# A change to a kernel

A Trainium2 kernel in Tile. Each change is traced through the code before it is run; then its result is given, and at the end why.

## The inputs

From the reference program:

~~~python
D_MODEL = 1024
BATCH = 1
SEQ = 128
DEPTH = 2
DEC_BATCH = 1
DEC_SEQ = 512
PAST_LEN = 128
GRID_W = 64
EPS = 1e-6
MLA_HEADS = 8
MLA_NOPE = 64
MLA_ROPE = 32
MLA_QK = MLA_NOPE + MLA_ROPE
MLA_V = 64
MLA_Q_RANK = 384
MLA_KV_RANK = 256
MLA_WIDTH = MLA_HEADS * MLA_V
ROPE_THETA = 10000.0
ATTN_BLOCK = 128
GDN_HEADS = 4
GDN_DK = 128
GDN_DV = 128
GDN_KW = GDN_HEADS * GDN_DK
GDN_VW = GDN_HEADS * GDN_DV
GDN_CHUNK = 64
CONV_W = 5
CM_GROUPS = 4
CM_CHUNK = 128
CM_WIDTH = 512
CM_GW = CM_WIDTH // CM_GROUPS
N_BRANCH = 3
BRANCH_W = 512
SPLIT_SIZES = (MLA_Q_RANK, MLA_KV_RANK, MLA_ROPE, MLA_WIDTH,
               2 * GDN_KW + GDN_VW, 2 * GDN_HEADS, 2 * GDN_HEADS, GDN_VW,
               CM_WIDTH, CM_WIDTH, CM_WIDTH, N_BRANCH * D_MODEL)
D_IN = sum(SPLIT_SIZES)
kernel_name = "hybrid_mla_gdn_chunkmlp_prefix_diffusion_step"
~~~

The reference program's inputs, by name, type and shape:

~~~text
x_prompt: float32 [1, 128, 1024]
x_sample: float32 [1, 512, 1024]
cache_ckv: float32 [1, 2, 128, 256]
cache_krope: float32 [1, 2, 128, 32]
state_gdn: float32 [1, 2, 2, 4, 128, 128]
c: float32 [1, 1024]
c_ctx: float32 [1024]
norm_g: float32 [2, 1024]
w_mod: float32 [2, 1024, 3072]
b_mod: float32 [2, 3072]
w_in: float32 [2, 1024, 7856]
q_a_norm: float32 [2, 384]
w_uq: float32 [2, 384, 768]
kv_a_norm: float32 [2, 256]
w_ukv: float32 [2, 256, 1024]
q_norm: float32 [2, 96]
k_norm: float32 [2, 96]
conv_w: float32 [2, 5, 1536]
a_log: float32 [2, 2, 4]
dt_bias: float32 [2, 2, 4]
gdn_onorm: float32 [2, 128]
cm_ln_g: float32 [2, 512]
cm_ln_b: float32 [2, 512]
w_s: float32 [2, 4, 128, 128]
b_s: float32 [2, 4, 128]
w_branch: float32 [2, 3, 512, 1024]
w_o: float32 [2, 1024, 1024]
~~~

## The kernel

This version passes the check below. Parts that the changes do not touch are left out, as marked.

~~~python
from contextlib import ExitStack
import concourse.bass as bass
import concourse.tile as tile
from concourse import mybir
from concourse._compat import with_exitstack
F32 = mybir.dt.float32
F32R = mybir.dt.float32r
I32 = mybir.dt.int32
AF = mybir.ActivationFunctionType
ALU = mybir.AluOpType
AX = mybir.AxisListType
PSUM = bass.MemoryType.PSUM
P = 128
NT = 640
NL = 512
HF = 320
KM = 8
DEPTH = 2
NB = {"G": 13, "V": 3, "qkv": 8, "C": 5, "D": 6, "ld": 1, "th": 4, "iv": 7, "Q": 8, "R": 12, "raw": 3, "hi": 3, "lo": 3}
EPS = 1e-6
HP = 100000
QK_SCALE = 96.0 ** -0.5
GELU_C = 0.7978845608028654
GELU_A = 0.044715
B_CQ, B_CKV, B_ZA, B_QKV, B_ZB, B_CU, B_CV, B_ZC, B_GL = 0, 3, 5, 9, 21, 25, 29, 33, 37
BLOCK_COLS = (
    [128 * j for j in range(3)]
    + [384 + 128 * j for j in range(2)]
    + [672 + 128 * j for j in range(4)]
    + [1184 + 128 * j for j in range(12)]
    + [2736 + 128 * j for j in range(4)]
# ... lines 32 to 39 left out
def trunk_kernel(ctx: ExitStack, tc: tile.TileContext, a, o, depth=DEPTH, dump=None):
    nc = tc.nc
    V, S, G, PE = nc.vector, nc.scalar, nc.gpsimd, nc.tensor
    const = ctx.enter_context(tc.tile_pool(name="const", bufs=1))
    lay = ctx.enter_context(tc.tile_pool(name="lay", bufs=2))
    sb = ctx.enter_context(tc.tile_pool(name="sb", bufs=2))
    ps = ctx.enter_context(tc.tile_pool(name="ps", bufs=2, space=PSUM))
    uid = [0]
    def T(shape, tag, dt=F32, bufs=None, pool=None):
        uid[0] += 1
        kw = {} if bufs is None else {"bufs": bufs}
        return (pool or sb).tile(shape, dt, tag=tag, name=f"{tag}_{uid[0]}", **kw)
    def pdense():
        return T([P, 512], "dn", pool=ps, bufs=2)
    def pnorm():
        return T([P, 512], "p2", pool=ps, bufs=2)
    def p1():
        return T([P, 512], "mm", pool=ps, bufs=2)
    def p2():
        return T([P, 1024], "p2", pool=ps, bufs=2)
    def X(tag, shape, dt=F32):
        return T(shape, tag, dt, bufs=NB[tag])
    def rsqrt(v, y, w):
        V.tensor_scalar(w.bitcast(I32), v.bitcast(I32), 1, None, ALU.logical_shift_right)
        V.tensor_scalar(y.bitcast(I32), w.bitcast(I32), -1.0, float(0x5F3759DF), ALU.mult, ALU.add)
        for _ in range(3):
            V.tensor_tensor(w, v, y, ALU.mult)
            V.scalar_tensor_tensor(w, w, -0.5, y, ALU.mult, ALU.mult)
            V.scalar_tensor_tensor(y, w, 1.5, y, ALU.add, ALU.mult)
        return y
    def R(shape):
        return X("R", shape)
    def dbg(name, t):
        if dump and name in dump:
            nc.sync.dma_start(dump[name], t)
    def cload(name, shape):
        t = T(shape, "c_" + name, pool=const)
        nc.sync.dma_start(t, a[name])
        return t
    cc = cload("cc", [P, KM, 2])
    sel = cload("sel", [P, 2])
    ident = cload("ident", [P, P])
    dram = ctx.enter_context(tc.tile_pool(name="dram", bufs=1, space=bass.MemoryType.DRAM))
# ... lines 83 to 85 left out
    LE, GE, GT, LT, ONE = range(5)
    m01 = T([P, 2], "c_m01", pool=const)
# ... lines 88 to 94 left out
    cth = T([P, KM, 2], "c_cth", pool=const)
    S.activation(cth, cc, AF.Tanh, scale=0.5)
    V.scalar_tensor_tensor(cth, cth, 1.0, cc, ALU.add, ALU.mult)
    V.tensor_scalar(s32[:, :, 0:2], cth, 0.5, None, ALU.mult)
    def wload(src):
        w = X("raw", [P, 512])
        nc.sync.dma_start(w[:, 0 : src.shape[1]], src)
        return w
    def split_w(w, hi, lo):
        S.copy(hi, w)
        V.tensor_tensor(lo, w, hi, ALU.subtract)
    def wsplit(src, m=P):
        n = src.shape[1]
        w, hi, lo = wload(src), X("hi", [P, 512], F32R), X("lo", [P, 512], F32R)
        with tc.high_priority(HP):
            split_w(w[:, 0:n], hi[:, 0:n], lo[:, 0:n])
        return [(hi[:, c : c + m], lo[:, c : c + m]) for c in range(0, n, m)]
    def mm3(out, ah, al, bh, bl, start, stop):
        PE.matmul(out, ah, bh, start=start, stop=False)
        PE.matmul(out, ah, bl, start=False, stop=False)
        PE.matmul(out, al, bh, start=False, stop=stop)
    def dense(wk, xh, xl, evac, m=P):
        for hf in range(2):
            acc = pdense()
            cs = slice(hf * HF, hf * HF + HF)
            for k, (wh, wl) in enumerate(wk):
                mm3(acc[0:m, 0:HF], wh, wl, xh[k][:, cs], xl[k][:, cs], k == 0, k == len(wk) - 1)
            with tc.high_priority(HP):
                evac(acc[0:m, 0:HF], hf * HF, hf * HF + HF)
    class Mod:
        def __init__(self, l):
            self.l = l
            self.bm = T([P, 24], "bmod", pool=lay)
            nc.sync.dma_start(self.bm, a["b_mod"][l])
            self.ng = T([P, KM], "normg", pool=lay)
            nc.sync.dma_start(self.ng, a["norm_g"][l])
            self.raw = T([P, 24, 2], "mod", pool=lay)
            self.todo = None
            self.sc = T([P, KM, 2], "scale", pool=lay)
            self.gate = T([P, KM, 2], "gate", pool=lay)
        def block(self, j, tag):
            acc = p2()
            for hf in range(2):
                w = X(tag, [P, 4, P])
                nc.sync.dma_start(w, a["w_mod"][self.l, j, hf])
                for q in range(4):
                    PE.matmul(acc[32 * q : 32 * q + 32, 0:P], s32[:, 4 * hf + q, :], w[:, q, :], start=(hf == 0), stop=(hf == 1), tile_position=(0, 32 * q))
            rows = T([P, P], "mrow", bufs=2)
            S.copy(rows, acc[:, 0:P])
            self.flush()
            self.todo = (j, rows)
        def flush(self):
            if self.todo is None:
                return
            (j, rows), self.todo = self.todo, None
            pm = p1()
            PE.matmul(pm[:, 0:2], rows, sel, start=True, stop=True)
            m = self.raw[:, j, :]
            S.activation(m, pm[:, 0:2], AF.Identity, bias=self.bm[:, j : j + 1])
            k = j % 8
            if j // 8 == 1:
                V.tensor_scalar(self.sc[:, k, :], m, 1.0, self.ng[:, k : k + 1], ALU.add, ALU.mult)
            if j // 8 == 2:
                V.tensor_scalar(self.gate[:, k, :], m, 0.25, None, ALU.mult)
    STREAMS = ((0, NL, 0), (NL, NT, 1))
    def norm_add(k):
        if k == 0:
            nsum[0] = X("C", [P, NT])
        sq = nsum[0] if k == 0 else X("C", [P, NT])
        S.activation(sq, xt[k], AF.Square)
        if 0 < k < KM - 1:
            V.tensor_tensor(nsum[0], nsum[0], sq, ALU.add)
        return sq
    def norm_end(sq):
        pn = pnorm()
        for t in range(5):
            for n, s_ in enumerate((nsum[0], sq)):
                PE.matmul(pn[:, 8 * t : 8 * t + 1], s_[:, t * P : (t + 1) * P], masks[:, ONE, 0:1], start=(n == 0), stop=(n == 1))
        var, rstd = R([P, 5]), R([P, 5])
        V.tensor_scalar(var, pn[:, 0:40].rearrange("p (a b) -> p a b", b=8)[:, :, 0], 1.0 / 1024, EPS, ALU.mult, ALU.add)
        rsqrt(var, rstd, R([P, 5]))
        prs = p2()
        for t in range(5):
            PE.matmul(prs[:, t * P : (t + 1) * P], rstd[:, t : t + 1].broadcast_to([P, P]), ident, start=True, stop=True)
        rs = X("C", [P, NT])
        S.copy(rs, prs[:, 0:NT])
        return rs
    def make_h(rs, md, k):
        n, full = X("qkv", [P, NT]), X("qkv", [P, NT])
        hi = T([P, NT], f"hh{k}", F32R, bufs=1)
        lo = T([P, NT], f"hl{k}", F32R, bufs=1)
        V.tensor_tensor(n, xt[k], rs, ALU.mult)
        for c0, c1, s in STREAMS:
            S.activation(full[:, c0:c1], n[:, c0:c1], AF.Identity, scale=md.sc[:, k, s : s + 1], bias=md.raw[:, k, s : s + 1])
        S.copy(hi, full)
        V.tensor_tensor(lo, full, hi, ALU.subtract)
        return hi, lo
    def tanh2(psrc, tag="th"):
        t = X("th", [P, HF])
        S.activation(t, psrc, AF.Tanh, scale=0.5)
        return t
    def split2(f):
        hi = X("qkv", [P, NT], F32R)
        S.copy(hi, f)
        lo = X("qkv", [P, NT], F32R)
        V.tensor_tensor(lo, f, hi, ALU.subtract)
        return hi, lo
    def spill(t):
        uid[0] += 1
        d_ = dram.tile([P, NT], F32, tag=f"sp{uid[0]}", name=f"sp{uid[0]}")
        nc.sync.dma_start(d_, t)
        return d_
    mods = []
    nsum = [None]
    def layer(l, md, hh, hl, fill):
        K = Kern()
        def lvec(name, shape, src=None):
            t = T(shape, "l_" + name, pool=lay)
            nc.sync.dma_start(t, a[name][l] if src is None else src)
            return t
        def win(b, evac):
            dense(wsplit(a["w_in"][l, b, 0]) + wsplit(a["w_in"][l, b, 1]), hh, hl, evac)
        smallT = X("C", [48, NT])
        dense(wsplit(a["w_small"][l], 48), hh, hl, lambda acc, c0, c1: V.tensor_copy(smallT[:, c0:c1], acc), m=48)
        pt = p1()
# ... lines 220 to 232 left out
        ya = T([P, 5, 8], "g_ya", bufs=1)
        S.activation(ya, xa, AF.Abs)
        S.activation(ya, ya, AF.Exp, scale=-1.0)
# ... lines 236 to 241 left out
        acc = T([P, 5, 8], "g_acc", bufs=1)
# ... lines 243 to 259 left out
        E = T([P, 5, 5, 8], "g_E", bufs=1)
# ... lines 261 to 272 left out
            def evac(acc, c0, c1):
                if c0 == 0:
                    S.copy(buf[:, 2:322], acc)
                else:
                    S.copy(buf[:, 322:514], acc[:, 0:192])
                    S.copy(buf[:, 518:646], acc[:, 192:320])
# ... lines 279 to 287 left out
        brB = []
        def qkv_head(h):
            out = []
            for j in (h, 4 + h, 8 + h):
                t = X("qkv", [P, 5, P])
                conv_block(j, (t[:, 0:4, :], t[:, 4, :]))
                out.append(t)
            return out
        def gdn_head(h, qT, kT, vT):
# ... lines 297 to 325 left out
            for d in range(2):
                V.tensor_tensor(res[:, d, :], E[:, 2 + d, :, 4 * d + h], rk, ALU.mult)
                V.tensor_tensor(br_[:, d, :], beta[:, :, 4 * d + h], rk, ALU.mult)
                V.tensor_tensor(br2[:, d, :], br_[:, d, :], rk, ALU.mult)
                V.tensor_tensor(res[:, d, :], res[:, d, :], br_[:, d, :], ALU.mult)
            pv = p2()
            for t in range(5):
                PE.transpose(pv[:, t * P : (t + 1) * P], vT[:, t, :], ident)
            vt = X("G", [P, 5, P])
            V.tensor_tensor(vt, pv[:, 0:640].rearrange("p (a b) -> p a b", b=P), ir.unsqueeze(2).broadcast_to([P, 5, P]), ALU.mult)
            at = [X("G", [P, 5, P]), X("G", [P, 5, P])]
            v5 = lambda p_: p_[:, 0:640].rearrange("p (a b) -> p a b", b=P)
            pgq, pgk = p2(), p2()
            for t in range(5):
                PE.matmul(pgq[:, t * P : (t + 1) * P], kT[:, t, :], qT[:, t, :], start=True, stop=True)
# ... lines 341 to 344 left out
            for d in range(2):
                V.tensor_tensor(at[d], at[1], masks[:, (LE, GE)[d], :].unsqueeze(1).broadcast_to([P, 5, P]), ALU.mult)
            yield
            Y = inverse(Bc, br2)
# ... lines 349 to 352 left out
                dbg(f"Yb{l}", Y[1])
            vn = [X("V", [P, 5, P]), X("V", [P, 5, P])]
            z = X("V", [P, 5, P])
            st = []
            for d in range(2):
                s0 = T([P, P], "Q", bufs=NB["Q"])
                nc.sync.dma_start(s0, a["state"][l, d, h])
                st.append(s0)
            zdone = [0] * 5
            def vnew(d, t, rp):
                pvn = p1()
                PE.matmul(pvn[:, 0:P], Y[d][:, t, :], rp, start=True, stop=True)
                S.activation(vn[d][:, t, :], pvn[:, 0:P], AF.Copy, scale=br2[:, d, t : t + 1])
                if t != (3, 0)[d]:
                    vs = T([P, P], "Q", bufs=NB["Q"])
                    V.tensor_scalar(vs, pvn[:, 0:P], res[:, d, t : t + 1], None, ALU.mult)
                    return vs
            def att_out(t, acc_z):
                po = p1()
                PE.matmul(po[:, 0:P], at[0][:, t, :], vn[0][:, t, :], start=True, stop=False)
                PE.matmul(po[:, 0:P], at[1][:, t, :], vn[1][:, t, :], start=False, stop=True)
                if acc_z:
                    V.tensor_tensor(z[:, t, :], po[:, 0:P], z[:, t, :], ALU.add)
                else:
                    V.tensor_copy(z[:, t, :], po[:, 0:P])
            for d in range(2):
                vs = vnew(d, 4, vt[:, 4, :])
                pc = p1()
                PE.matmul(pc[:, 0:P], kt_[:, 4, :], vs, start=True, stop=True)
                sc_ = T([P, P], "Q", bufs=NB["Q"])
                V.tensor_copy(sc_, pc[:, 0:P])
                nc.sync.dma_start(o["new_state"][l, d, h], sc_)
            att_out(4, False)
            for step in range(4):
                for d in range(2):
                    t = step if d == 0 else 3 - step
                    col = 4 * d + h
                    pks = p1()
                    PE.matmul(pks[:, 0:P], kT[:, t, :], st[d], start=True, stop=True)
                    PE.matmul(pks[:, P : 2 * P], qT[:, t, :], st[d], start=True, stop=True)
                    rp = T([P, P], "Q", bufs=NB["Q"])
                    V.scalar_tensor_tensor(rp, pks[:, 0:P], nE[:, d, t, col : col + 1], vt[:, t, :], ALU.mult, ALU.add)
                    if zdone[t] == 0:
                        S.activation(z[:, t, :], pks[:, P : 2 * P], AF.Copy, scale=E[:, d, t, col : col + 1])
                    else:
                        V.scalar_tensor_tensor(z[:, t, :], pks[:, P : 2 * P], E[:, d, t, col : col + 1], z[:, t, :], ALU.mult, ALU.add)
                    vs = vnew(d, t, rp)
                    if step < 3:
                        pkv = p1()
                        PE.matmul(pkv[:, 0:P], kt_[:, t, :], vs, start=True, stop=True)
                        sn = T([P, P], "Q", bufs=NB["Q"])
                        V.scalar_tensor_tensor(sn, st[d], E[:, 4, t, col : col + 1], pkv[:, 0:P], ALU.mult, ALU.add)
                        st[d] = sn
# ... lines 406 to 408 left out
            ssz = T([P, 5], "ssz", bufs=2)
            junk = T([P, P], "Q", bufs=NB["Q"])
            for t in range(5):
                S.activation(junk, z[:, t, :], AF.Square, accum_out=ssz[:, t : t + 1])
            sg = T([P, 5], "sg", bufs=2)
            V.tensor_scalar(sg, r[:, 0, :], 128.0 ** -0.5, None, ALU.mult)
            f = T([P, 5], "fz", bufs=2)
            V.tensor_tensor(f, sg, sg, ALU.mult)
            V.tensor_tensor(f, f, ssz, ALU.mult)
            V.tensor_scalar(f, f, 1.0 / 128, EPS, ALU.mult, ALU.add)
            f = rsqrt(f, R([P, 5]), R([P, 5]))
            V.tensor_tensor(f, f, sg, ALU.mult)
            V.tensor_tensor(z, z, f.unsqueeze(2).broadcast_to([P, 5, P]), ALU.mult)
            if h == 0:
                dbg(f"z{l}", z)
            for t0, t1 in ((0, 4), (4, 5)):
                n = (t1 - t0) * P
                pz = p1()
                for t in range(t0, t1):
                    PE.transpose(pz[:, (t - t0) * P : (t - t0 + 1) * P], z[:, t, :], ident)
                S.activation(z[:, t0:t1, :].rearrange("p a b -> p (a b)"), pz[:, 0:n], AF.Copy, scale=onorm[:, 0:1])
            brB.append(spill(z.rearrange("p a b -> p (a b)")))
        def inverse(B, br2):
            u4 = lambda t_: t_.rearrange("p (d a) b -> p d a b", d=2)
            Br = X("iv", [P, 5, 32])
            for q in range(4):
                qs = slice(32 * q, 32 * q + 32)
                S.copy(Br[qs], B[qs, :, qs])
            B32 = X("iv", [P, 10, 32])
            V.tensor_tensor(u4(B32), Br.unsqueeze(1).broadcast_to([P, 2, 5, 32]), br2.unsqueeze(3).broadcast_to([P, 2, 5, 32]), ALU.mult)
            Bd = X("iv", [P, 10, 16])
            V.tensor_scalar(Bd, B32[:, :, 0:16], m01[:, 0:1], None, ALU.mult)
            V.scalar_tensor_tensor(Bd, B32[:, :, 16:32], m01[:, 1:2], Bd, ALU.mult, ALU.add)
            MIR = [16 * (j // 16) + 15 - j % 16 for j in range(32)]
            B16 = X("iv", [P, 5, 16])
            V.stream_shuffle(B16, Bd[:, 5:10, 15::-1], MIR)
            V.tensor_copy(Bd[:, 5:10], B16)
            Y16 = X("iv", [P, 10, 16])
            S.copy(Y16, i16.unsqueeze(1).broadcast_to([P, 10, 16]))
            for s in range(15):
                n = 15 - s
                sh = X("iv", [P, 10, 16])
                V.stream_shuffle(sh[:, :, 0:n], Bd[:, :, s + 1 : 16], [16 * (j // 16) + s for j in range(32)])
                V.tensor_tensor(sh[:, :, 0:n], sh[:, :, 0:n], Y16[:, :, s : s + 1].broadcast_to([P, 10, n]), ALU.mult)
                V.tensor_tensor(Y16[:, :, s + 1 : 16], Y16[:, :, s + 1 : 16], sh[:, :, 0:n], ALU.subtract)
            Ym = X("iv", [P, 5, 16])
            V.stream_shuffle(Ym, Y16[:, 5:10, 15::-1], MIR)
            Ya = X("iv", [P, 10, 32])
            for c in range(2):
                cs = slice(16 * c, 16 * c + 16)
                S.activation(Ya[:, 0:5, cs], Y16[:, 0:5], AF.Copy, scale=m01[:, c : c + 1])
                V.tensor_scalar(Ya[:, 5:10, cs], Ym, m01[:, c : c + 1], None, ALU.mult)
            YaT = X("iv", [P, 10, 32])
            V.transpose(YaT, Ya)
            Bm = X("iv", [P, 10, 32])
            V.tensor_tensor(u4(Bm), u4(B32), msk16.unsqueeze(2).broadcast_to([P, 2, 5, 32]), ALU.mult)
            pa = p2()
            for u in range(10):
                for q in range(4):
                    qs = slice(32 * q, 32 * q + 32)
                    PE.matmul(pa[qs, 32 * u : 32 * u + 32], Bm[qs, u, :], YaT[qs, u, :], start=True, stop=True, tile_position=(32 * q, 32 * q))
            t1 = X("iv", [P, 10, 32])
            S.copy(t1, pa[:, 0:320].rearrange("p (a b) -> p a b", b=32))
            pb = p2()
            for u in range(10):
                for q in range(4):
                    qs = slice(32 * q, 32 * q + 32)
                    PE.matmul(pb[qs, 32 * u : 32 * u + 32], t1[qs, u, :], Ya[qs, u, :], start=True, stop=True, tile_position=(32 * q, 32 * q))
            Y2 = X("iv", [P, 10, 32])
            V.tensor_tensor(Y2, Ya, pb[:, 0:320].rearrange("p (a b) -> p a b", b=32), ALU.subtract)
            Y2T = X("iv", [P, 10, 32])
            V.transpose(Y2T, Y2)
            V.tensor_tensor(u4(Y2T), u4(Y2T), br2.unsqueeze(3).broadcast_to([P, 2, 5, 32]), ALU.mult)
            Y = [X("G", [P, 5, P]), X("G", [P, 5, P])]
            for d in range(2):
                G.memset(Y[d], 0.0)
            YT = X("iv", [P, 5, 64])
            G.memset(YT, 0.0)
            for q in range(4):
                qs = slice(32 * q, 32 * q + 32)
                S.copy(Y[0][qs, :, qs], Y2[qs, 0:5])
                V.tensor_copy(Y[1][qs, :, qs], Y2[qs, 5:10])
                d = 0 if q < 2 else 1
                c = 32 * (q % 2)
                (S.copy if q % 2 else V.tensor_copy)(YT[qs, :, c : c + 32], Y2T[qs, 5 * d : 5 * d + 5, :])
            pc = p2()
            for t in range(5):
                for b in range(2):
                    a0, a1 = 64 * b, 64 * b + 32
                    s0, s1 = slice(a0, a0 + 32), slice(a1, a1 + 32)
                    cs = slice(32 * t, 32 * t + 32)
                    PE.matmul(pc[s1, cs], B[s0, t, s1], Y2T[s0, t, :], start=True, stop=True, tile_position=(a0, a1))
                    PE.matmul(pc[s0, cs], B[s1, t, s0], Y2T[s1, 5 + t, :], start=True, stop=True, tile_position=(a1, a0))
            t2 = X("iv", [P, 5, 32])
            S.copy(t2, pc[:, 0:160].rearrange("p (a b) -> p a b", b=32))
            pd = p2()
            for t in range(5):
                for b in range(2):
                    a0, a1 = 64 * b, 64 * b + 32
                    s0, s1 = slice(a0, a0 + 32), slice(a1, a1 + 32)
                    cs = slice(32 * t, 32 * t + 32)
                    PE.matmul(pd[s0, cs], t2[s1, t, :], Y2[s1, t, :], start=True, stop=True, tile_position=(a1, a0))
                    PE.matmul(pd[s1, cs], t2[s0, t, :], Y2[s0, 5 + t, :], start=True, stop=True, tile_position=(a0, a1))
            pe = p2()
            for t in range(5):
                cs = slice(32 * t, 32 * t + 32)
                PE.matmul(pe[32:64, cs], Y2[32:64, t, :], t2[32:64, t, :], start=True, stop=True, tile_position=(32, 32))
                PE.matmul(pe[64:96, cs], Y2[64:96, 5 + t, :], t2[64:96, t, :], start=True, stop=True, tile_position=(64, 64))
            v3 = lambda p_, sl: p_[sl, 0:160].rearrange("p (a b) -> p a b", b=32)
            for b in range(2):
# ... lines 519 to 521 left out
            for d, s0, c in ((0, slice(32, 64), 0), (1, slice(64, 96), 32)):
                V.scalar_tensor_tensor(YT[s0, :, c : c + 32], v3(pe, s0), -1.0, br2[s0, d, :].unsqueeze(2).broadcast_to([32, 5, 32]), ALU.mult, ALU.mult)
            lo_, up_ = slice(0, 64), slice(64, 128)
            pf = p2()
            for t in range(5):
                cs = slice(64 * t, 64 * t + 64)
                PE.matmul(pf[up_, cs], B[lo_, t, up_], YT[lo_, t, :], start=True, stop=True, tile_position=(0, 64))
                PE.matmul(pf[lo_, cs], B[up_, t, lo_], YT[up_, t, :], start=True, stop=True, tile_position=(64, 0))
            t3 = X("iv", [P, 5, 64])
            S.copy(t3, pf[:, 0:320].rearrange("p (a b) -> p a b", b=64))
            pg_ = p2()
            for t in range(5):
                cs = slice(64 * t, 64 * t + 64)
                PE.matmul(pg_[lo_, cs], t3[up_, t, :], Y[0][up_, t, up_], start=True, stop=True, tile_position=(64, 0))
                PE.matmul(pg_[up_, cs], t3[lo_, t, :], Y[1][lo_, t, lo_], start=True, stop=True, tile_position=(0, 64))
            V.tensor_scalar(Y[0][lo_, :, up_], pg_[lo_, 0:320].rearrange("p (a b) -> p a b", b=64), -1.0, None, ALU.mult)
            V.tensor_scalar(Y[1][up_, :, lo_], pg_[up_, 0:320].rearrange("p (a b) -> p a b", b=64), -1.0, None, ALU.mult)
            return Y
        def silu_block(b, tag):
            zt = X(tag, [P, NT])
            def evac(acc, c0, c1):
                th = tanh2(acc)
                V.scalar_tensor_tensor(zt[:, c0:c1], th, 1.0, acc, ALU.add, ALU.mult)
            win(b, evac)
            return zt
        def gelu_block(b, tag):
            gt_ = T([P, NT], tag, bufs=1)
            def evac(acc, c0, c1):
                q_ = X("th", [P, HF])
                S.activation(q_, acc, AF.Square)
                V.scalar_tensor_tensor(q_, q_, 1.0 / GELU_A, acc, ALU.add, ALU.mult)
                S.activation(q_, q_, AF.Tanh, scale=GELU_C * GELU_A)
                V.scalar_tensor_tensor(gt_[:, c0:c1], q_, 1.0, acc, ALU.add, ALU.mult)
            win(b, evac)
            return gt_
        wsT = X("C", [P, 4, P])
        nc.sync.dma_start(wsT, a["w_sT"][l])
        bsb = X("C", [P, 512])
        nc.sync.dma_start(bsb, a["b_s"][l].partition_broadcast(P))
        lng = lvec("cm_ln_g", [P, 4])
        lnb = lvec("cm_ln_b", [P, 4])
        prs = pdense()
        PE.matmul(prs, masks[:, ONE, :], wsT.rearrange("p a b -> p (a b)"), start=True, stop=True)
        b2 = X("C", [P, 4, P])
        for q in range(4):
            V.scalar_tensor_tensor(b2[:, q, :], prs[:, q * P : (q + 1) * P], lnb[:, q : q + 1], bsb[:, q * P : (q + 1) * P], ALU.mult, ALU.add)
        lngh = T([P, 4], "lngh", bufs=1)
        V.tensor_scalar(b2, b2, 0.5, None, ALU.mult)
        V.tensor_scalar(lngh, lng, 0.5, None, ALU.mult)
        heads = [qkv_head(0), qkv_head(1)]
        gd = [gdn_head(0, *heads[0])]
        next(gd[0])
        gd.append(gdn_head(1, *heads[1]))
        next(gd[1])
        next(gd[0])
        next(gd[0], None)
        gv = [gelu_block(B_CV + q, f"ya{q}") for q in range(4)]
        heads.append(qkv_head(2))
        gd.append(gdn_head(2, *heads[2]))
        next(gd[2])
        next(gd[1])
        next(gd[1], None)
        vnt = []
        mv = T([P, 5, 2], "mv", bufs=1)
        for t in range(5):
            pt = pdense()
            for q in range(4):
                PE.transpose(pt[:, q * P : (q + 1) * P], gv[q][:, t * P : (t + 1) * P], ident)
            st6 = T([P, 6], "st6", bufs=2)
            V.bn_stats(st6, pt)
            V.bn_aggr(mv[:, t, :], st6)
            vx = X("D", [P, 512])
            S.copy(vx, pt)
            vnt.append(vx)
        lv = R([P, 5])
        V.tensor_scalar(lv, mv[:, :, 1], 4.0 * EPS, None, ALU.add)
        lrs = rsqrt(lv, R([P, 5]), R([P, 5]))
        for t in range(5):
            V.tensor_scalar(vnt[t], vnt[t], mv[:, t, 0:1], lrs[:, t : t + 1], ALU.subtract, ALU.mult)
        cu = [gelu_block(B_CU + q, f"ya{4 + q}") for q in range(4)]
        heads.append(qkv_head(3))
        gd.append(gdn_head(3, *heads[3]))
        next(gd[3])
        next(gd[2])
        next(gd[2], None)
        brC = []
        for q in range(4):
            zc = silu_block(B_ZC + q, "D")
            V.tensor_tensor(cu[q], cu[q], zc, ALU.mult)
            for t0, t1 in ((0, 4), (4, 5)):
                n, cs = t1 - t0, slice(t0 * P, t1 * P)
                psv = pdense()
                for t in range(t0, t1):
                    PE.matmul(psv[:, (t - t0) * P : (t - t0 + 1) * P], vnt[t][:, q * P : (q + 1) * P], wsT[:, q, :], start=True, stop=True)
                sv = X("ld", [P, 4, P])
                V.scalar_tensor_tensor(sv[:, 0:n, :], psv[:, 0 : n * P].rearrange("p (a b) -> p a b", b=P), lngh[:, q : q + 1],
                                       b2[:, q, :].unsqueeze(1).broadcast_to([P, n, P]), ALU.mult, ALU.add)
                V.tensor_tensor(cu[q][:, cs], cu[q][:, cs], sv[:, 0:n, :].rearrange("p a b -> p (a b)"), ALU.mult)
            brC.append(cu[q])
        next(gd[3])
        next(gd[3], None)
        yacc = []
        left = [12]
        def mod_fill():
            left[0] -= 1
            for _ in range(-(-len(fill) // (left[0] + 1))):
                u, j = fill.pop(0)
                if u != l:
                    md.flush()
                mods[u].block(j, "G")
        def branch(n, brs):
            bh, bl = [], []
            for q, f in enumerate(brs):
                if n == 0:
                    mod_fill()
                if n < 2:
                    u = X("ld", [P, NT])
                    nc.sync.dma_start(u, f)
                    f = silu_block((B_ZA, B_ZB)[n] + q, "C")
                    V.tensor_tensor(f, f, u, ALU.mult)
                hi, lo = split2(f)
                bh.append(hi)
                bl.append(lo)
            for m in range(KM):
# ... lines 646 to 648 left out
                def ev1(acc, c0, c1):
                    ga[c0] = X("th", [P, HF])
                    S.activation(ga[c0], acc, AF.Tanh, scale=0.5)
# ... lines 652 to 656 left out
                def ev2(acc, c0, c1):
                    if first:
                        V.scalar_tensor_tensor(y[:, c0:c1], ga[c0], 1.0, acc, ALU.add, ALU.mult)
                    else:
                        V.scalar_tensor_tensor(ga[c0], ga[c0], 1.0, acc, ALU.add, ALU.mult)
                        V.tensor_tensor(y[:, c0:c1], y[:, c0:c1], ga[c0], ALU.add)
# ... lines 663 to 669 left out
        kcos = T([P, 6, 32], "rt_c", bufs=1)
        V.tensor_tensor(kcos, cos, kn32.unsqueeze(1).broadcast_to([P, 6, 32]), ALU.mult)
        sw = T([P, 2, 2, 8], "rt_w", bufs=1)
        w4 = kn32.rearrange("p (a b c) -> p a b c", a=2, b=2)
        V.tensor_copy(sw[:, :, 0, :], w4[:, :, 1, :])
        V.tensor_copy(sw[:, :, 1, :], w4[:, :, 0, :])
        ksin = T([P, 6, 32], "rt_s", bufs=1)
        V.tensor_tensor(ksin, sin, sw.rearrange("p a b c -> p (a b c)").unsqueeze(1).broadcast_to([P, 6, 32]), ALU.mult)
        ones1 = masks[:, ONE, 0:1]
        def lowrank(b0, n, norm, tag):
            his, los, sqs = [], [], []
            for j in range(n):
                hi = X("D" if n == 3 else "C", [P, NT], F32R)
                lo = X("D" if n == 3 else "C", [P, NT], F32R)
                sq = X("qkv", [P, NT])
                his.append(hi)
                los.append(lo)
                sqs.append(sq)
                def evac(acc, c0, c1):
                    S.activation(hi[:, c0:c1], acc, AF.Copy, scale=norm[:, j : j + 1])
                    V.scalar_tensor_tensor(lo[:, c0:c1], acc, norm[:, j : j + 1], hi[:, c0:c1], ALU.mult, ALU.subtract)
                    S.activation(sq[:, c0:c1], acc, AF.Square)
                    if tag == "ckv" and c0:
                        S.copy(ckvc[:, j, :], acc[:, 192:320])
                win(b0 + j, evac)
            pss = p1()
            for t in range(5):
                for j in range(n):
                    PE.matmul(pss[:, t : t + 1], sqs[j][:, t * P : (t + 1) * P], ones1, start=(j == 0), stop=(j == n - 1))
            return his, los, pss
        ckvc = T([P, 2, P], "iv", bufs=NB["iv"])
        cqh, cql, pss = lowrank(B_CQ, 3, qa, "cq")
        rqv = R([P, 5])
        V.tensor_scalar(rqv, pss[:, 0:5], 1.0 / 384, EPS, ALU.mult, ALU.add)
        rq = rsqrt(rqv, T([P, 5], "rq", bufs=1), R([P, 5]))
        rq2 = T([P, 5], "rq2", bufs=1)
        V.tensor_tensor(rq2, rq, rq, ALU.mult)
        V.tensor_scalar(rq2, rq2, 1.0 / 96, None, ALU.mult)
        ckh, ckl, pss = lowrank(B_CKV, 2, kva, "ckv")
        rkv = T([P, 6], "rkv", bufs=1)
        V.memset(rkv[:, 5:6], 1.0)
        rkvv = R([P, 5])
        V.tensor_scalar(rkvv, pss[:, 0:5], 1.0 / 256, EPS, ALU.mult, ALU.add)
        rsqrt(rkvv, rkv[:, 0:5], R([P, 5]))
        rkv2 = T([P, 6], "rkv2", bufs=1)
        V.tensor_tensor(rkv2, rkv, rkv, ALU.mult)
        V.tensor_scalar(rkv2, rkv2, 1.0 / 96, None, ALU.mult)
        pt = p1()
        cks = T([P, 2, P], "iv", bufs=NB["iv"])
        for j in range(2):
            V.tensor_scalar(cks[:, j, :], ckvc[:, j, :], kva[:, j : j + 1], None, ALU.mult)
            PE.transpose(pt[:, j * P : (j + 1) * P], cks[:, j, :], ident)
        nck = T([P, 256], "iv", bufs=NB["iv"])
        V.tensor_scalar(nck, pt[:, 0:256], rkv[:, 4:5], None, ALU.mult)
        nc.sync.dma_start(o["new_ckv"][l], nck)
        cch = T([P, 2, P], "iv", bufs=NB["iv"])
        nc.sync.dma_start(cch, a["cache_ckvT"][l])
        cchh = T([P, 2, P], "iv", F32R, bufs=NB["iv"])
        cchl = T([P, 2, P], "iv", F32R, bufs=NB["iv"])
        for j in range(2):
            S.copy(cchh[:, j, :], cch[:, j, :])
            V.tensor_tensor(cchl[:, j, :], cch[:, j, :], cchh[:, j, :], ALU.subtract)
        krt = T([P, 6, 32], "krt", bufs=1)
        V.tensor_copy(krt[:, 0:5, :], tok[:, :, 0:32])
# ... lines 734 to 748 left out
        def awsplit(src, n):
            w, hi, lo = X("G", [P, 576]), X("G", [P, 576], F32R), X("G", [P, 576], F32R)
            nc.sync.dma_start(w[:, 0:n], src)
            split_w(w[:, 0:n], hi[:, 0:n], lo[:, 0:n])
            return hi, lo
# ... lines 754 to 839 left out
        def softmax(src, n, pr, j, t, out):
            mx = T([P, 1], "mx1", bufs=3)
            V.tensor_reduce(mx, src, AX.X, ALU.max)
            sc_ = pr.scl[:, j, t : t + 1]
            V.scalar_tensor_tensor(mx, mx, -1.0, sc_, ALU.mult, ALU.mult)
            ls = T([P, 1], "ls1", bufs=3)
            S.activation(out, src, AF.Exp, scale=sc_, bias=mx[:, 0:1], accum_out=ls[:, 0:1])
            V.reciprocal(ls, ls)
            V.tensor_scalar(out, out, ls[:, 0:1], None, ALU.mult)
        def latent_tile(pr, qt):
            qs = slice(qt * P, (qt + 1) * P)
            PT = []
# ... lines 852 to 906 left out
        for k in range(KM):
            hi_ = T([P, NT], f"hh{k}", F32R, bufs=1)
            S.copy(hi_, yacc[k])
            lo_ = T([P, NT], f"hl{k}", F32R, bufs=1)
            V.tensor_tensor(lo_, yacc[k], hi_, ALU.subtract)
            yh.append(hi_)
            yl.append(lo_)
        last = l == depth - 1
        for m in range(KM):
            wk = wsplit(a["w_o"][l, m, 0]) + wsplit(a["w_o"][l, m, 1])
            xo = X("ld", [P, NT])
            nc.sync.dma_start(xo, xsrc[m])
            xn = T([P, NT], f"ya{m}", bufs=1)
            def evac(acc, c0, c1):
                cuts = ((0, c1, 0),) if c0 == 0 else ((c0, NL, 0), (NL, c1, 1))
                for b0, b1, s in cuts:
                    V.scalar_tensor_tensor(xn[:, b0:b1], acc[:, b0 - c0 : b1 - c0], md.gate[:, m, s : s + 1], xo[:, b0:b1], ALU.mult, ALU.add)
            dense(wk, yh, yl, evac)
            if last:
                nc.sync.dma_start(o["y"][:, m, :], xn)
            else:
                xt[m] = xn
                xsrc[m] = spill(xn)
                sq = norm_add(m)
        return None if last else sq
    for k in range(KM):
        xt[k] = T([P, NT], f"ya{k}", bufs=1)
        nc.sync.dma_start(xt[k], a["xT"][:, k, :])
    for name, t in (("masks", masks), ("m01", m01), ("i16", i16), ("msk16", msk16), ("cos", cos), ("sin", sin), ("ropeT", ropeT)):
        nc.sync.dma_start(t, a[name])
    mods.extend(Mod(l) for l in range(depth))
    for k in range(KM):
        sq = norm_add(k)
    rs = norm_end(sq)
    hs = []
    for k in range(KM):
        mods[0].block(k, "G")
        mods[0].block(8 + k, "G")
        mods[0].flush()
        hs.append(make_h(rs, mods[0], k))
    for l in range(depth):
        fill = [] if l else [(0, j) for j in range(16, 24)]
        if l + 1 < depth:
            fill += [(l + 1, j) for j in range(16)]
        sq = layer(l, mods[l], [h[0] for h in hs], [h[1] for h in hs], fill)
        if l + 1 < depth:
            rs = norm_end(sq)
            for j in range(16, 24):
                mods[l + 1].block(j, "G")
            mods[l + 1].flush()
            hs = [make_h(rs, mods[l + 1], k) for k in range(KM)]
def shape_constants(np):
    p = np.arange(128)
# ... lines 960 to 964 left out
    low = (p % 32) < 16
    m01 = np.stack([low, ~low], 1)
    i16 = (p[:, None] % 16) == np.arange(16)[None, :]
    c32 = np.arange(32)
# ... lines 969 to 972 left out
    ang = np.stack([(tok // 64).astype(np.float32)[:, None] * inv, (tok % 64).astype(np.float32)[:, None] * inv], 1)
    cs, sn = np.cos(ang), np.sin(ang)
    cos = np.stack([cs, cs], 2).reshape(4, 128, 32)
    sin = np.stack([-sn, sn], 2).reshape(4, 128, 32)
    ropeT = np.concatenate([np.ones((64, 640))] + [np.concatenate([t.reshape(512, 32).T, np.full((32, 128), v)], 1) for t, v in ((cos, 1.0), (sin, 0.0))], 0)
    cos = np.concatenate([cos, np.ones((2, 128, 32))], 0).transpose(1, 0, 2)
    sin = np.concatenate([sin, np.zeros((2, 128, 32))], 0).transpose(1, 0, 2)
    return {"ident": f(np.eye(128)), "masks": f(masks), "m01": f(m01), "i16": f(i16), "msk16": f(msk16),
            "sel": f(sel), "cos": f(cos), "sin": f(sin), "ropeT": f(ropeT)}
def lay_out(np, x):
    f = np.ascontiguousarray
    L = DEPTH
    A = {k: np.asarray(v) for k, v in x.items()}
# ... lines 986 to 1020 left out
OUTS = {"y": (128, 8, 640), "new_ckv": (2, 128, 256), "new_krope": (2, 128, 32), "new_state": (2, 2, 4, 128, 128)}
def kernel(**inputs):
# ... lines 1023 to 1027 left out
    a = {k: nc.dram_tensor(f"in_{k}", v.shape, mybir.dt.from_np(v.dtype), kind="ExternalInput").ap() for k, v in arrays.items()}
    o = {k: nc.dram_tensor(f"out_{k}", s, F32, kind="ExternalOutput").ap() for k, s in OUTS.items()}
# ... lines 1030 to 1041 left out
~~~

## The check

Each version is built for the chip and then run in the instruction-level simulator with its race detector on. The run must end, and the outputs must be finite and agree with the reference within bounds. A version can fail by a data race, a semaphore race, a deadlock, NaN or inf, wrong values, a read of memory that it has not written, or a refusal by the build. The simulator fills memory that was never written with NaN and refuses most reads of bytes that still belong to an earlier tile. Tile gives a tile its slot at its first write; tiles of one tag take their slots in the order in which the code first writes them, while other ready work may be reordered; a deadlock over slots is found when the kernel is built.

## Change 1, to the kernel above

~~~diff
--- before.py
+++ after.py
@@ -16,7 +16,7 @@
 HF = 320
 KM = 8
 DEPTH = 2
-NB = {"G": 13, "V": 3, "qkv": 8, "C": 5, "D": 6, "ld": 1, "th": 4, "iv": 7, "Q": 8, "R": 12, "raw": 3, "hi": 3, "lo": 3}
+NB = {'G': 14, 'V': 3, 'qkv': 7, 'C': 5, 'D': 6, 'ld': 1, 'th': 4, 'iv': 7, 'Q': 7, 'R': 12, 'raw': 3, 'hi': 3, 'lo': 3}
 EPS = 1e-6
 HP = 100000
 QK_SCALE = 96.0 ** -0.5
@@ -129,24 +129,26 @@
             self.ng = T([P, KM], "normg", pool=lay)
             nc.sync.dma_start(self.ng, a["norm_g"][l])
             self.raw = T([P, 24, 2], "mod", pool=lay)
-            self.todo = None
+            self.todo = []
             self.sc = T([P, KM, 2], "scale", pool=lay)
             self.gate = T([P, KM, 2], "gate", pool=lay)
-        def block(self, j, tag):
-            acc = p2()
+        def block(self, j, tag, psum=p2):
+            acc = psum()
             for hf in range(2):
                 w = X(tag, [P, 4, P])
                 nc.sync.dma_start(w, a["w_mod"][self.l, j, hf])
                 for q in range(4):
                     PE.matmul(acc[32 * q : 32 * q + 32, 0:P], s32[:, 4 * hf + q, :], w[:, q, :], start=(hf == 0), stop=(hf == 1), tile_position=(0, 32 * q))
-            rows = T([P, P], "mrow", bufs=2)
+            rows = T([P, P], "mrow", bufs=3)
             S.copy(rows, acc[:, 0:P])
-            self.flush()
-            self.todo = (j, rows)
+            self.todo.append((j, rows))
+            if len(self.todo) > 2:
+                self.finish()
         def flush(self):
-            if self.todo is None:
-                return
-            (j, rows), self.todo = self.todo, None
+            while self.todo:
+                self.finish()
+        def finish(self):
+            j, rows = self.todo.pop(0)
             pm = p1()
             PE.matmul(pm[:, 0:2], rows, sel, start=True, stop=True)
             m = self.raw[:, j, :]
@@ -941,9 +943,11 @@
     hs = []
     for k in range(KM):
         mods[0].block(k, "G")
-        mods[0].block(8 + k, "G")
-        mods[0].flush()
-        hs.append(make_h(rs, mods[0], k))
+        mods[0].block(8 + k, "G", pdense)
+        if k:
+            hs.append(make_h(rs, mods[0], k - 1))
+    mods[0].flush()
+    hs.append(make_h(rs, mods[0], KM - 1))
     for l in range(depth):
         fill = [] if l else [(0, j) for j in range(16, 24)]
         if l + 1 < depth:
~~~

### Trace

1. Hunks in order.
- `NB`: tag `G` goes 13→14, `qkv` 8→7, `Q` 8→7.
- `Mod.__init__`: `self.todo` becomes a list.
- `Mod.block`: it takes `psum=p2`, tag `mrow` goes to 3 slots, (j, rows) is appended, and `finish` is called once above 2 entries.
- `flush`/`finish`: `flush` drains the list; `finish` pops the oldest entry and runs the old flush body on tag `mm`.
- Main loop: block 8+k takes its bank from `pdense`, `make_h` lags by one k, and a flush plus a last `make_h` are added at the end.

2. Space. A `G` slot is as large as its largest tile, at least `[P, 5, P]` fp32 = 2560 B per partition. A `qkv` slot is 2560 B (`[P, NT]`, 640 words). A `Q` slot is 512 B and `mrow` is 512 B. The sum is +2560 −2560 −512 +512 = 0. SBUF does not grow. PSUM tags stay `dn` 2 banks, `p2` 2×2 banks, `mm` 2 banks, 8 in all.

3. The queue. For k=0, block(0) gives todo=[0] and block(8) gives [0,8], with no make_h. For k=1, block(1) gives [0,8,1] and `finish` pops 0; block(9) gives [8,1,9] and pops 8, leaving [1,9]; then `make_h(rs, mods[0], 0)` reads `raw[:,0]` and `sc[:,0]`. Both were written by the finishes of j=0 and j=8 (`j // 8 == 1` writes `sc`). A middle trip k=4 pops 3 and 11 before make_h(3). At k=7, 6 and 14 are popped and make_h(6) follows; the flush then pops 7 and 15 before make_h(7). Every shift and scale is written before its read.

4. Do three `mrow` slots suffice? At the append up to three rows are alive, and the oldest is consumed by `PE.matmul(pm[:, 0:2], rows, sel, ...)` immediately after. The fourth tile is first written only after that pop was coded, so its slot can be freed by instructions ahead of it. In layer 0 `fill` holds 24 entries over 12 calls, two each; at u=1 `md.flush()` empties mods[0] before mods[1] holds rows. At most two rows of mods[1] wait afterwards, and they are popped by `flush`. In layer 1 `fill` is empty and the range is zero. Gate blocks 16..23 are all finished by the first u=1 flush, before `md.gate` is read. This closes.

5. The `pdense` accumulator. It is `[P, 512]`, and the matmuls write columns 0:128 at four column tiles, quadrant q at partitions 32q. Each quadrant has its own hf=0 start and hf=1 accumulate. The Trainium skill's PSUM page has the `first_mm` clearing act per bank × written quadrant, so the four groups do not clear each other. One bank suffices for 128 columns, and `S.copy(rows, acc[:, 0:P])` is a legal ScalarE read. All four matmuls of a pass use row tile rows 0..127, so no different row tiles meet in the bank.

6. `make_h` with 7 `qkv` slots. It takes `n` and `full`, both dead after the `lo` subtraction. Two at a time is well inside 7.

7. `qkv` in heads. `heads = [qkv_head(0), qkv_head(1)]` makes 6 live tiles. `qkv_head(2)` is coded after gd[0] has been run to its end, so heads 1 and 2 make 6 again; likewise 2 and 3. Whether `conv_block` takes further `qkv` tiles is left out, so nothing is concluded there.

8. `qkv` in `lowrank`. `sq` takes one per j: 3 for `cq`, 2 for `ckv`, all freed by the `pss` matmuls. It fits.

9. `qkv` in `branch`. For each `f` in `brs`, `hi, lo = split2(f)` and both are appended to `bh` and `bl`. `split2` draws both from tag `qkv`: `hi = X("qkv", [P, NT], F32R)` and `lo = X("qkv", [P, NT], F32R)`. How long is `brs`? `brC` gets one entry for each q in range(4) and `brB` one per head, 4 heads; the 512-wide branch is four blocks of 128. So 2×4 = 8 tiles of `qkv` are built before `for m in range(KM)`.

10. Are all eight alive at once? The lines after ev2 are partly left out, so the dense call itself is not printed. But `bh` and `bl` are collected over all q before the m loop, and `ev2` accumulates a projected `acc` for each m into `y`. Nothing else printed consumes them, and the projection needs all four blocks for every m. `dense` reads `xh[k]` and `xl[k]` for k=0..3 inside one accumulation, m=0 through m=7.

11. Slots by hand with 7, taking earlier `qkv` tiles as released: hi0, lo0, hi1, lo1, hi2, lo2, hi3 fill slots 0..6. lo3's first write, `V.tensor_tensor(lo, f, hi, ALU.subtract)`, needs one of them released. The earliest release is that of lo0, which waits for its last reader, in m=7's dense. Can m=7 run before lo3 exists? m=0's group needs `mm3(..., xl[3])` with lo3 before its stop, and its `acc` is one of only two `dn` slots, freed only after evac. Both halves of m=0 hold both slots and wait for lo3, so m=7 can never get an accumulator. The cycle is lo3 write → lo0 release → m=7 matmul → `dn` slot → m=0 evac → lo3. No engine reordering breaks it, since each link is a data or slot dependency. With 8 slots the same count fits exactly.

12. Remaining places. `Q` at 7: `gdn_head` holds two states plus `rp`, `vs`, `sn` for the running step, about five, while interleaved heads run their recurrences in sequence; no overflow shows in printed lines. `G` at 14 only relaxes.

13. Weighing. The `Mod` queue, the extra `mrow` slot and the `pdense` bank all close. The lowered `qkv` count leaves branch's eight simultaneously live split tiles one slot short on every schedule, which is forecast to be found as a slot deadlock when the kernel is built, before any value is computed. The one unseen link is the dense call over `bh`/`bl`, whose role the printed evacuations make plain.

Verdict before the run: it deadlocks (chance of passing: 3 in 100).

### Result

The version deadlocked.

~~~text
DeadlockException: Deadlock detected!
Tile ld_1660_8033 (needed by I-8034, InstDMACopy from kernel.py::641) is waiting for a slot of tag 'ld' of pool 'sb' (bufs=1); all of that tag's slots are held by ld_1646_7957.
Tile qkv_1517_7147 (needed by I-7148, InstTensorTensor from kernel.py::202) is waiting for a slot of tag 'qkv' of pool 'sb' (bufs=7); all of that tag's slots are held by qkv_1510_7133, qkv_1511_7135, qkv_1512_7137, qkv_1513_7139, qkv_1514_7141, qkv_1515_7143, qkv_1516_7145.
Tile hi_1546_7319 (needed by I-7321, InstTensorCopy from kernel.py::104) is waiting for a slot of tag 'hi' of pool 'sb' (bufs=3); all of that tag's slots are held by hi_1530_7218, hi_1535_7252, hi_1538_7258.
Tile raw_1561_7418 (needed by I-7419, InstDMACopy from kernel.py::101) is waiting for a slot of tag 'raw' of pool 'sb' (bufs=3); all of that tag's slots are held by raw_1545_7317, raw_1550_7351, raw_1553_7357.
Tile dn_1540_7262 (needed by I-7263, InstMatmult from kernel.py::113) is waiting for a slot of tag 'dn' of pool 'ps' (bufs=2); all of that tag's slots are held by dn_1532_7222, dn_1533_7236.
Tile G_2270_11419 (needed by I-11420, InstDMACopy from kernel.py::139) is waiting for a slot of tag 'G' of pool 'sb' (bufs=14); all of that tag's slots are held by G_2237_11294, G_2238_11300, G_2241_11309, G_2242_11315, G_2245_11324, G_2246_11330, G_2250_11343, G_2251_11349, G_2255_11362, G_2256_11368, G_2260_11381, G_2261_11387, G_2265_11400, G_2266_11406.
If the tiles on a line above must be live at the same time, raise bufs= for their tag or give some of them another tag.
  line 1034, in kernel: with tile.TileContext(nc) as tc:
~~~

## Trying a fix

Steps 9 to 11 found this fault. `qkv_1517_7147`, the last `lo` of `split2`, waits at bufs=7 while `qkv_1510_7133` to `qkv_1516_7145` hold every slot; `dn` is the other side of the cycle. `'qkv': 7` must become 8, paid for by the extra `G` slot.

~~~diff
--- before.py
+++ after.py
@@ -17,5 +17,5 @@
 KM = 8
 DEPTH = 2
-NB = {'G': 14, 'V': 3, 'qkv': 7, 'C': 5, 'D': 6, 'ld': 1, 'th': 4, 'iv': 7, 'Q': 7, 'R': 12, 'raw': 3, 'hi': 3, 'lo': 3}
+NB = {'G': 13, 'V': 3, 'qkv': 8, 'C': 5, 'D': 6, 'ld': 1, 'th': 4, 'iv': 7, 'Q': 7, 'R': 12, 'raw': 3, 'hi': 3, 'lo': 3}
 EPS = 1e-6
 HP = 100000
~~~

Eight slots hold the four `hi` and four `lo` tiles, so `dense` can finish and free both `dn` slots. `G` at 13 is the count that passed, and the queue keeps no weight tile alive longer. Space equals the passing kernel: 512 B from `Q` pays for the third `mrow`. The risk is `Q` at 7: the printed head needs about five, but left-out attention lines may need eight. That risk is moderate. Chance of passing: 77 in 100.

The patched version passed the check.

The run confirms that eight `qkv` slots close the deadlock and that the version passes with `Q` at 7, a risk that the forecast tied to left-out attention lines; the patched version was not run on a chip. The patch cures the fault and keeps the `Mod` queue, the third `mrow` slot and the `pdense` bank, giving up the extra `G` slot and the saved `qkv` slot. "must become 8" is too strong: the message also offers another tag for some tiles.

## Why change 1 failed

The deciding rule is in the message: tiles of one tag that must be live together need at least as many slots as there are tiles, unless some of them take another tag. Every projection in `branch` reads all four `split2` pairs, and m=0's two halves hold both `dn` slots until the last `lo` is written, so no order that Tile may choose for these lines lowers the count. Before the change, `"qkv": 8` gave these same lines exactly the slots they need.

On a chip. The build stops while the instructions are being ordered, so no program exists and nothing reaches a chip.

The trace in hindsight. The forecast was right, and steps 9 to 11 decided it. The queue pops in step 3, the 24 fills in step 4 and the zero SBUF balance in step 2 hold when recounted. Steps 10 and 11 relied on the unprinted `dense` calls over `bh` and `bl`; the result supports them. The twelve `mod_fill` calls of step 4 and the "about five" `Q` tiles of step 12 rested partly on left-out lines. The patched version passed with the queue, the `pdense` bank and `Q` at 7 in place, so the check found no second fault in them.

To carry over. When a tag's slot count is lowered, count the tiles that must be live together, such as those appended to lists before their first consumer loop, here two per block over four blocks in `branch`, and check that the last of them does not wait on a reader that itself needs it.
